# A change to a kernel

A Trainium2 kernel in raw Bass for eight cores. Each change is traced through the code before it is run; then its result is given, and at the end why.

## The inputs

From the reference program:

~~~python
D_MODEL = 1024
BATCH = 1
SEQ = 1024
DEPTH = 1
CTX_LEN = 256
GRID_W = 64
MLA_HEADS = 16
QK_NOPE = 64
QK_ROPE = 32
V_DIM = 64
Q_LORA = 256
KV_LORA = 128
ROPE_PAIRS = QK_ROPE // 4
ROPE_BASE = 10000.0
Q_BLOCK = 128
ATTN_SCALE = (QK_NOPE + QK_ROPE) ** -0.5
D_INNER = 2 * D_MODEL
SSM_HEAD_DIM = 64
SSM_HEADS = D_INNER // SSM_HEAD_DIM
SSM_GROUPS = 8
D_STATE = 128
D_CONV = 5
CHUNK = 128
CONV_DIM = D_INNER + 2 * SSM_GROUPS * D_STATE
D_FF = 4 * D_MODEL
N_MOD = 6
EPS = 1e-6
IN_SPLITS = (Q_LORA, KV_LORA, QK_ROPE, D_INNER, CONV_DIM, 2 * SSM_HEADS, D_MODEL, D_MODEL)
D_IN_PROJ = Q_LORA + KV_LORA + QK_ROPE + D_INNER + CONV_DIM + 2 * SSM_HEADS + 2 * D_MODEL
kernel_name = "hybrid_mla_ssd_dit_block"
~~~

The reference program's inputs, by name, type and shape, before any split over the cores:

~~~text
x: float32 [1, 1024, 1024]
c: float32 [1, 1024]
ctx: float32 [1, 256, 1024]
c_ctx: float32 [1024]
norm1_g: float32 [1, 1024]
norm2_g: float32 [1, 1024]
w_mod: float32 [1, 1024, 6144]
b_mod: float32 [1, 6144]
w_in: float32 [1, 1024, 8672]
q_a_g: float32 [1, 256]
w_uq: float32 [1, 256, 1536]
kv_a_g: float32 [1, 128]
w_ukv: float32 [1, 128, 2048]
qk_q_g: float32 [1, 96]
qk_k_g: float32 [1, 96]
conv_w: float32 [1, 5, 4096]
conv_b: float32 [1, 4096]
dt_bias: float32 [1, 2, 32]
a_log: float32 [1, 2, 32]
d_skip: float32 [1, 2, 32]
ssm_norm_g: float32 [1, 2048]
w_proj_a: float32 [1, 1024, 1024]
w_proj_b: float32 [1, 2048, 1024]
w_out: float32 [1, 1024, 1024]
w_mlp1: float32 [1, 1024, 4096]
w_mlp2: float32 [1, 4096, 1024]
~~~

## The kernel

This version passes the check below. Parts that the changes do not touch are left out, as marked.

~~~python
from contextlib import ExitStack
import numpy as np
import concourse.bass as bass
from concourse import mybir
F32 = mybir.dt.float32
F32R = mybir.dt.float32r
ALU = mybir.AluOpType
ACT = mybir.ActivationFunctionType
AX_X = mybir.AxisListType.X
CORES = 8
P = 128
D = 1024
KD = D // P
NLAT, NCTX = 1024, 256
NTOK = NLAT + NCTX
LT, CT = NLAT // P, NCTX // P
NT = LT + CT
OWN = CT
# ... lines 19 to 24 stand in the diff
QL, KVL = 256, 128
DI = 2 * D
SH, GROUPS, DS = 32, 8, 128
R = SH // GROUPS
HP = DI // SH
GC = DI // GROUPS
TAPS = 5
PAD = TAPS // 2
# ... lines 33 to 40 left out
COL_C = COL_B + GROUPS * DS
COL_DT = COL_C + GROUPS * DS
COL_GA = COL_DT + 2 * SH
# ... lines 44 to 47 left out
K_IDENT, K_MASKS, K_EDGE, K_SCAN = 0, P, 5 * P, 5 * P + 2 * NT * PAD
K_ALL = K_SCAN + NT * 2
def bcast(ap, *shape):
    return ap.to_broadcast([ap.shape[0], *shape])
class Chain:
    def __init__(self, eng, sem):
        self.eng, self.sem, self.n = eng, sem, 0
# ... lines 55 to 65 left out
    def sem(self, name):
        return self.nc.alloc_semaphore(name=name)
def root(pool, step, out, squares, width, minus_half):
    step(pool.tensor_scalar(squares, squares, 1.0 / width, EPS, ALU.mult, ALU.add))
    return pool.tensor_tensor(out, squares, minus_half[:, 0:out.shape[-1]], ALU.pow)
def split(eng, lo, raw, hi):
    return eng.tensor_tensor(lo, raw, hi, ALU.subtract)
# ... lines 73 to 76 left out
RANGES = tuple((t, t + 2) for t in range(0, NT, 2))
# ... lines 78 to 81 left out
def norm_in(k, block, keep, hH, hL, hown, load_more, raw, raw_in):
# ... lines 83 to 85 left out
    with ExitStack() as st:
        sb = lambda n, s, dt=F32: k.sb(st, n, s, dt)
        sem = lambda n: k.sem("n_" + n)
# ... lines 89 to 100 left out
        ps = k.banks(st, "ps_norm")
# ... lines 102 to 131 left out
        def _(pe):
# ... lines 133 to 151 left out
            def turn_rows(b):
                pe.wait_ge(row_ok, b + 1)
                if b == 0:
                    pe.wait_ge(sel_ok, 1)
                for c in range(4):
                    j = 4 * b + c
                    ins = pe.matmul(ps[:, 2, 2 * j:2 * j + 2], mrow[:, b % 2, c * P:(c + 1) * P], sel[:], start=True, stop=True)
                ins.then_inc(mod_turned, 1)
# ... lines 160 to 186 left out
        def _(dve):
# ... lines 188 to 190 left out
            dve.tensor_reduce(sel[:], ident.rearrange("p (j s) -> p s j", j=P // QUAD)[:, 0:2], AX_X, ALU.add).then_inc(sel_ok, 1)
# ... lines 192 to 209 left out
            dve.tensor_tensor(s, s, bcast(n1[:].unsqueeze(2), KD, 2), ALU.mult).then_inc(mod_ok, 1)
# ... lines 211 to 245 left out
        def rounded(act, r):
# ... lines 247 to 250 left out
            if r == own:
                act.activation(hown[:, :, PAD:PAD + P], h[:, :, OWN % 2 * P:(OWN % 2 + 1) * P], ACT.Copy).then_inc(own_ok, 1)
            if r == after:
                c0 = (OWN + 1) % 2 * P
                act.activation(hown[:, :, PAD + P:], h[:, :, c0:c0 + PAD], ACT.Copy).then_inc(own_ok, 1)
            if r == before:
                act.activation(hown[:, :, 0:PAD], h[:, :, 2 * P - PAD:], ACT.Copy).then_inc(own_ok, 1)
            act.activation(hH[:, :, columns(r)], h, ACT.Copy).then_inc(hi_ok, 1)
# ... lines 259 to 276 left out
XW_RING = 4
# ... lines 278 to 281 left out
SEG_ALL = TURN_ALL = (0, 1, 2)
# ... lines 283 to 298 left out
def ssd_params(k, st):
    sb = lambda n, s: k.sb(st, n, s)
    return ([sb(n, [P, 2 * SH]) for n in ("bias", "nega")]
            + [sb("skip2", [P, 2, SH]), sb("conv", [P, GROUPS, 4, TAPS + 1]), sb("gains", [P, GROUPS, 2]), sb("gT", [P, 3]), sb("gr", [P, ROPE])])
# ... lines 303 to 309 left out
def ssd(k, block, norm, params, par_in, keep, hH, hL, hown, cqT, ckvT, kr, uT, raw, raw_in, wH, wL):
    nc, io, last = k.nc, k.io, Handed()
# ... lines 312 to 316 left out
    scan = const[:, K_SCAN:K_ALL]
    N = NT * 2 * SH
    with ExitStack() as st:
        sb = lambda n, s, dt=F32: k.sb(st, n, s, dt)
        sem = lambda n: k.sem("s_" + n)
        xw = sb("xw", [P, XW_RING, 2 * GC])
        tk = sb("tk", [P, NT, GC + DS])
        wc = sb("wc", [P, KD, P])
        ones = sb("ones", [P, P])
        skip = sb("skip", [P, SH])
        W = sb("W", [P, NT, 2, SH])
        DT, EA = (sb(n, [P, 2, SH]) for n in ("DT", "EA"))
        DA = [sb(n, [P, 2, SH], F32R) for n in ("DAH", "DAL")]
# ... lines 330 to 334 left out
        H = sb("H", [P, 2 * GC])
        EC = sb("EC", [P, R * P])
        both = sb("both", [P, 2, R * P])
        sr = [sb(n, [P, 2, R * P], F32R) for n in ("srH", "srL")]
        cbm = ones
        xo = sb("xo_s", [P, GC])
        t1 = sb("t1", [P, 2, GC])
        xd = sb("xd", [P, GC])
        zs = sb("zs", [P, 2, GC])
        u = sb("u", [P, GC])
        ss = sb("ss_s", [P, 3, 2 * NT + 1])
        ssu = sb("ss_u", [P, 3])
        ps = k.banks(st, "ps_ssd")
        v, m, e, l, u_t, dA = (tk[:].rearrange("p t n -> p (t n)")[:, j * N:(j + 1) * N] for j in range(6))
        cs = xw[:].rearrange("p s n -> p (s n)")[:, 0:NT * KV_W].rearrange("p (t n) -> p t n", t=NT)
        cq = xw[:].rearrange("p s n -> p (s n)")[:, NT * KV_W:NT * KV_W + QL]
# ... lines 351 to 353 left out
        junk = t1[:, 0]
        wc_in, rope_in, hi_ok, lo_ok, first_used = sem("wc_in"), sem("rope_in"), sem("hi_ok"), sem("lo_ok"), sem("first_used")
        ring_mm, ring_ev, dt_ev = sem("ring_mm"), sem("ring_ev"), sem("dt_ev")
        turn_mm, turn_ev = sem("turn_mm"), sem("turn_ev")
# ... lines 358 to 364 stand in the diff
        chain_v, chain_a, chain_p = sem("chain_v"), sem("chain_a"), sem("chain_p")
        h = (hH, hL)
        w = (wH, wL)
        def piece(i, k_rows):
            return [t[:, i % FRONT_SPLIT].rearrange("p (k n) -> p k n", k=k_rows) for t in w]
        def wait_piece_used(eng, i):
            if i == 0:
                eng.wait_ge(first_used, 1)
            elif i < SMALL_ITEMS:
                eng.wait_ge(ring_mm, NT)
            elif i < SMALL_ITEMS + CQ_ITEMS:
# ... lines 376 to 379 left out
                    eng.wait_ge(ring_mm, job_of(g, j, len(SEGS) - 1) + 1)
                else:
                    eng.wait_ge(z_mm, g + 1)
        def per_head(ap, n=R):
# ... lines 384 to 389 stand in the diff
        def _(sp):
            def load(i):
                sp.wait_ge(lo_ok, i - FRONT_RAW + 1)
# ... lines 393 to 395 left out
            for g in range(GROUPS):
# ... lines 397 to 406 left out
        def _(pe):
# ... lines 408 to 425 left out
            def small():
                last = len(RANGES) - 1
                for r, (t0, t1) in enumerate(RANGES):
# ... lines 429 to 431 left out
                    for t in (t0, t1 - 1):
                        ring(t)
                        if r < last or t == t0:
                            for a, b in SMALL_PARTS[:2]:
                                small_part(t, a, b)
                        if t == t0 and r < last:
                            norm.turn_pair(r + 1)
                    norm.wait_split(pe, r)
                    if r < last:
# ... lines 441 to 459 left out
            def stream(g, ct, segs=SEG_ALL):
                i = item_of(g, ("xs0", "xs1", "B")[ct])
                pe.wait_ge(lo_ok, i + 1)
                wp = piece(i, KD)
                for seg in segs:
                    tok, width = SEGS[seg]
                    o = ring(job_of(g, ct, seg))
                    for kk in range(KD):
                        for a, b in PARTS:
                            ins = pe.matmul(o[:, 0:width], wp[a][:, kk], h[b][:, kk, tok:tok + width],
                                            start=kk == 0 and (a, b) == PARTS[0], stop=kk == KD - 1 and (a, b) == PARTS[-1])
                    ins.then_inc(ring_mm, 1)
# ... lines 472 to 477 left out
            def z_own(g):
                if g >= 1:
                    pe.wait_ge(z_ev, g)
                    pe.wait_ge(cbm_ok, g)
                for half, what in enumerate(("z0", "z1")):
# ... lines 483 to 485 left out
                    for kk in range(KD // 2):
                        k_all = half * KD // 2 + kk
                        for a, b in PARTS:
                            ins = pe.matmul(ps[:, 3, 0:GC], h[a][:, k_all, OWN * P:(OWN + 1) * P], wp[b][:, kk],
# ... lines 490 to 500 left out
            def decays():
# ... lines 502 to 504 left out
                for d, (end, own) in enumerate(((SLOW, UP), (SUP, LOW))):
                    pe.matmul(ps[:, 6 + d, 0:NT * SH], masks[:, end], three(dA)[:, :, d], start=True, stop=False)
                    pe.matmul(ps[:, 6 + d, 0:NT * SH], ones[:], three(u_t)[:, :, d], start=False, stop=True)
                    pe.matmul(ps[:, 6 + d, NT * SH:(NT + 1) * SH], masks[:, own], three(dA)[:, OWN, d], start=True, stop=True).then_inc(dec_mm, 1)
            def turn_rows(g, ct, cuts=TURN_ALL):
                what = ("xs0", "xs1", "B")[ct]
                pe.wait_ge(xb_ok, 4 * g + ct + 1)
                row = cv[:, (3 * g + ct) % 2]
                for j in cuts:
                    t0, t1_ = TURN_CUTS[j]
                    o = turn_bank(what, g, j)
                    for t in range(t0, t1_):
                        ins = pe.transpose(o[:, (t - t0) * P:(t - t0 + 1) * P], row[:, t * P:(t + 1) * P], ident)
                    ins.then_inc(turn_mm, 1)
            def state(g, begin=0, end=len(STATE_TILES)):
                if g >= 1 and begin == 0:
                    pe.wait_ge(t1_ok, g)
                for n in range(begin, end):
                    t = STATE_TILES[n]
                    if n == 0 or t in (TURN_CUTS[1][0], TURN_CUTS[2][0]):
# ... lines 525 to 546 stand in the diff
                ins.then_inc(yo_mm, 1)
            def own_y(g):
                pe.wait_ge(ec_ok, g + 1)
                pe.wait_ge(xo_ok, g + 1)
                for r in range(R):
                    ins = pe.matmul(ps[:, 7, r * P:(r + 1) * P], EC[:, r * P:(r + 1) * P], xo[:, r // 2 * P:(r // 2 + 1) * P], start=True, stop=True)
                ins.then_inc(y_mm, 1)
            def turn_u(g):
# ... lines 555 to 561 left out
            for g in range(GROUPS):
                stream(g, 0, (0, 1))
                if g >= 1:
                    turn_rows(g - 1, 2, (0, 1))
                stream(g, 0, (2,))
                if g >= 1:
                    turn_rows(g - 1, 2, (2,))
                    state(g - 1, 0, STATE_FIRST)
                stream(g, 1, (0,))
                if g >= 1:
                    state(g - 1, STATE_FIRST)
                if g >= 2:
                    turn_u(g - 2)
                stream(g, 1, (1, 2))
                if g == 0:
# ... lines 577 to 586 stand in the diff
                    z_own(g)
                c_own(g)
                if g >= 1:
                    own_y(g - 1)
                turn_rows(g, 1, (0, 1))
# ... lines 592 to 598 stand in the diff
            def hi(i):
                act.wait_ge(raw_in[i % FRONT_RAW], 16 * (i // FRONT_RAW + 1))
                if i >= FRONT_SPLIT:
                    wait_piece_used(act, i - FRONT_SPLIT)
                act.activation(wH[:, i % FRONT_SPLIT], raw[:, i % FRONT_RAW], ACT.Copy).then_inc(hi_ok, 1)
            def rows_in(g, ct, segs=SEG_ALL):
                for seg in segs:
# ... lines 606 to 610 left out
                    act.activation(pre[:, tok // P:(tok + width) // P, PAD:PAD + P],
                                   ps[:, n % 3, 0:width].rearrange("p (t n) -> p t n", n=P), ACT.Copy).then_inc(ring_ev, 1)
            def c_in(g):
                n = job_of(g, 3)
                act.wait_ge(ring_mm, n + 1)
                if g >= 1:
# ... lines 617 to 626 stand in the diff
                act.activation(row, row, ACT.Silu).then_inc(xb_ok, 1)
            def turned(*job):
                n = TURN[job]
                act.wait_ge(turn_mm, n + 1)
                return ps[:, 4 + n % 2]
            def rows_turned(g, ct, cuts=TURN_ALL):
                what = ("xs0", "xs1", "B")[ct]
                if g == 0 and ct == 0:
                    act.wait_ge(tab_ok, 1)
                if g >= 1 and ct == 0:
                    act.wait_ge(xd_ok, g)
                if g >= 1 and ct == 2:
                    act.wait_ge(st_mm, len(STATE_TILES) * g)
                for j in cuts:
                    t0, t1_ = TURN_CUTS[j]
                    o = turned(what, g, j)
                    act.activation(tk[:, t0:t1_, ct * P:(ct + 1) * P], o[:, 0:(t1_ - t0) * P].rearrange("p (t n) -> p t n", n=P),
                                   ACT.Copy).then_inc(turn_ev, 1)
# ... lines 645 to 650 left out
            def compressed_norm():
                step(act.activation(junk, cq, ACT.Square, accum_out=ss[:, 0, 2 * NT:]))
                for cols, width in ((slice(0, NT), KVL), (slice(NT, 2 * NT), ROPE), (slice(2 * NT, 2 * NT + 1), QL)):
                    step(act.activation(ss[:, 1, cols], ss[:, 0, cols], ACT.Ln, bias=eps[:], scale=1.0 / width))
                act.activation(ss[:, 2], ss[:, 1], ACT.Exp, scale=-0.5).then_inc(rs_c, 1)
            def compressed_out():
                for j in range(3):
                    o = turned("ckv", 0, j)
                    n_kv = min(4, NT - 4 * j)
                    ins = act.activation(ckvT[:, 4 * j * P:(4 * j + n_kv) * P], o[:, 0:n_kv * P], ACT.Copy, scale=gT[:, 2:3])
                    for c in range(4 - n_kv):
                        ins = act.activation(cqT[:, c], o[:, (n_kv + c) * P:(n_kv + c + 1) * P], ACT.Copy, scale=gT[:, c:c + 1])
                    ins.then_inc(turn_ev, 1)
            def tables():
                for d in range(2):
                    act.wait_ge(dec_mm, d + 1)
                    act.activation(W[:, :, d], ps[:, 6 + d, 0:NT * SH].rearrange("p (c h) -> p c h", c=NT), ACT.Exp)
                    act.activation(EA[:, d], ps[:, 6 + d, NT * SH:(NT + 1) * SH], ACT.Exp).then_inc(act_ok, 1)
            def own_decay(g):
                act.wait_ge(seg_mm, g + 1)
                if g >= 1:
                    act.wait_ge(y_mm, g)
                act.activation(EC[:], ps[:, 7], ACT.Exp).then_inc(e_ok, 1)
            def masked(g):
# ... lines 675 to 678 left out
                for part in range(2):
                    for d in range(2):
                        mask = masks[:, (UP, LOW)[d]]
                        for r in range(R):
                            ins = act.activation(sr[part][:, d, r * P:(r + 1) * P], mask, ACT.Copy, scale=DA[part][:, d, g * R + r:g * R + r + 1].bitcast(F32))
                ins.then_inc(sr_ok, 1)
# ... lines 685 to 694 left out
            def z_in(g):
# ... lines 696 to 698 left out
                act.activation(zs[:, g % 2], ps[:, 3, 0:GC], ACT.Silu).then_inc(z_ev, 1)
# ... lines 700 to 722 left out
            act.activation(cq, ps[:, JOB_CQ % 3, 0:QL], ACT.Copy).then_inc(ring_ev, 1)
# ... lines 724 to 730 left out
            for g in range(GROUPS):
# ... lines 732 to 746 left out
                if g >= 2:
                    u_out(g - 2)
                rows_in(g, 1, (1, 2))
# ... lines 750 to 760 stand in the diff
                    hi(item_of(g + 1, "xs0"))
                c_in(g)
                rows_turned(g, 1, (0, 1))
                z_in(g)
                rows_turned(g, 1, (2,))
                if g + 1 < GROUPS:
# ... lines 767 to 773 left out
            last.rows_turned, last.own_decay, last.own_norm, last.u_out, last.state_out = rows_turned, own_decay, own_norm, u_out, state_out
        @block.vector
        def _(dve):
            step = Chain(dve, chain_v)
            four = lambda a: a.rearrange("p (c d h) -> p c d h", c=NT, d=2)
            def small_out(t):
# ... lines 780 to 782 left out
                dve.tensor_tensor(v[:, t * 2 * SH:(t + 1) * 2 * SH], o[:, KV_W:KV_W + 2 * SH], bias[:], ALU.add).then_inc(dt_ev, 1)
            def tables_first():
# ... lines 785 to 792 left out
                dve.tensor_tensor(skip[:], skip2[:, 0], skip2[:, 1], ALU.add)
                dve.wait_ge(act_ok, 2)
                step(dve.tensor_scalar(u_t, e, 1.0, -1.0, ALU.add, ALU.add))
                step(dve.tensor_scalar(v, u_t, 0.0, None, ALU.is_equal))
                step(dve.tensor_tensor(u_t, u_t, v, ALU.add))
                step(dve.reciprocal(u_t, u_t))
                dve.wait_ge(act_ok, 3)
                step(dve.tensor_tensor(l, l, v, ALU.add))
                step(dve.tensor_tensor(l, l, e, ALU.mult))
                step(dve.tensor_tensor(l, l, u_t, ALU.mult))
                step(dve.tensor_tensor(m, l, m, ALU.add))
                step(dve.tensor_tensor(dA.rearrange("p (c h) -> p c h", c=NT), m.rearrange("p (c h) -> p c h", c=NT),
                                       bcast(nega[:].unsqueeze(1), NT, 2 * SH), ALU.mult))
                step(dve.tensor_tensor(per_head(e, 2 * NT), per_head(dA, 2 * NT), bcast(scan.unsqueeze(2), 2 * NT, SH), ALU.mult))
                step(dve.memset(u_t, 0.0))
                total, over = four(e), four(u_t)
                fwd = [t for t in reversed(STATE_TILES)]
                bwd = [t for t in STATE_TILES if t > OWN] + [0, 1]
                for n in range(1, len(STATE_TILES)):
                    for d, order in enumerate((fwd, bwd)):
                        ins = dve.tensor_tensor(over[:, order[n], d], over[:, order[n - 1], d], total[:, order[n - 1], d], ALU.add)
# ... lines 814 to 817 left out
            def compressed_scale():
                dve.wait_ge(rs_c, 1)
                dve.tensor_tensor(cs[:, :, 0:KVL], cs[:, :, 0:KVL], bcast(ss[:, 2, 0:NT].unsqueeze(2), NT, KVL), ALU.mult)
                dve.tensor_scalar(cq, cq, ss[:, 2, 2 * NT:], None, ALU.mult).then_inc(sc_ok, 1)
                step(dve.tensor_tensor(kr[:], cs[:, :, KVL:], bcast(ss[:, 2, NT:2 * NT].unsqueeze(2), NT, ROPE), ALU.mult))
                step(dve.tensor_tensor(kr[:], kr[:], bcast(gr[:].unsqueeze(1), NT, ROPE), ALU.mult))
# ... lines 824 to 826 left out
                for hf in range(2):
                    step(dve.tensor_tensor(halves(kb)[:, :, hf], halves(kr[:, CT:])[:, :, 1 - hf], halves(rope[:, 1])[:, :, hf], ALU.mult))
                step(dve.tensor_tensor(kr[:, CT:], ka, kb, ALU.add))
            def tables_last():
# ... lines 831 to 837 stand in the diff
                    if g >= 1:
                        dve.wait_ge(yo_mm, g)
                    out, tap_at = cvC[:], lambda j: preC[:, j:j + P]
                else:
# ... lines 842 to 848 left out
                cw = conv[:, g, ct]
                step(dve.tensor_scalar(out, tap_at(0), cw[:, 0:1], cw[:, TAPS:TAPS + 1], ALU.mult, ALU.add))
                for tap in range(1, TAPS):
                    ins = dve.scalar_tensor_tensor(out, tap_at(tap), cw[:, tap:tap + 1], out, ALU.mult, ALU.add)
# ... lines 853 to 858 stand in the diff
                    dve.wait_ge(ec_ok, g)
                dve.tensor_copy(cbm[:], ps[:, 3, GC:GC + P]).then_inc(cbm_ok, 1)
            def own_coefficients(g):
                dve.wait_ge(cbm_ok, g + 1)
                dve.wait_ge(e_ok, g + 1)
                dve.wait_ge(mix_ok, g + 1)
                step(dve.tensor_tensor(EC[:], EC[:], both[:, 0], ALU.mult))
                dve.tensor_tensor(per_head(EC[:]), per_head(EC[:]), bcast(cbm[:].unsqueeze(1), R, P), ALU.mult).then_inc(ec_ok, 1)
# ... lines 867 to 869 left out
                for d in range(2):
                    ins = dve.tensor_tensor(per_head(t1[:, d]), per_head(ps[:, 6, d * GC:(d + 1) * GC]),
                                            bcast(EA[:, d, g * R:(g + 1) * R].unsqueeze(2), R, HP), ALU.mult)
                ins.then_inc(t1_ok, 1)
            def own_gated(g):
# ... lines 875 to 879 left out
                dve.tensor_tensor(quads(u[:]), y_cols(ps[:, 7]), quads(xd[:]), ALU.add).then_inc(y_read, 1)
                dve.wait_ge(y_read, g + 1)
                dve.wait_ge(z_ev, g + 1)
                dve.tensor_tensor(u[:], u[:], zs[:, g % 2], ALU.mult).then_inc(u_ok, 1)
            def own_scaled(g):
# ... lines 885 to 901 left out
            dve.memset(pre[:, 1, PAD + P:], 0.0).then_inc(pads, 1)
            tables_first()
            compressed_scale()
# ... lines 905 to 910 stand in the diff
                convolve(g, 1)
                if g >= 1:
                    own_coefficients(g - 1)
                convolve(g, 2)
                if g >= 1:
                    own_gated(g - 1)
# ... lines 917 to 923 stand in the diff
            def lo(i):
                pool.wait_ge(hi_ok, i + 1)
                split(pool, wL[:, i % FRONT_SPLIT], raw[:, i % FRONT_RAW], wH[:, i % FRONT_SPLIT]).then_inc(lo_ok, 1)
            def halos(g, ct):
# ... lines 928 to 930 left out
                last, first, n = slice(P, P + PAD), slice(PAD, 2 * PAD), NT - 1
                pool.tensor_tensor(pre[:, CT + 1:, 0:PAD], pre[:, CT:n, last], edge[:, 0, CT + 1:], ALU.mult)
                pool.tensor_tensor(pre[:, CT, 0:PAD], pre[:, n, last], edge[:, 0, CT], ALU.mult)
                pool.tensor_tensor(pre[:, 1, 0:PAD], pre[:, 0, last], edge[:, 0, 1], ALU.mult)
# ... lines 935 to 941 left out
            def weighted(g):
                for j in range(3):
                    pool.wait_ge(turn_ev, TURN["xs1", g, j] + 1)
                pool.wait_ge(tab_ok, 1)
                for n, t in enumerate(STATE_TILES):
# ... lines 947 to 953 stand in the diff
                    ins.then_inc(xw_ok, 1)
            def own_x(g):
                if g >= 1:
                    pool.wait_ge(y_mm, g)
                own = per_head(tk[:, OWN, 0:GC])
                pool.tensor_copy(xo[:], tk[:, OWN, 0:GC]).then_inc(xo_ok, 1)
                if g >= 1:
                    pool.wait_ge(y_read, g)
                pool.tensor_tensor(per_head(xd[:]), own, bcast(skip[:, g * R:(g + 1) * R].unsqueeze(2), R, HP), ALU.mult).then_inc(xd_ok, 1)
            def mixed(g):
                if g >= 1:
                    pool.wait_ge(ec_ok, g)
                for d in range(2):
                    ins = pool.tensor_tensor(per_head(both[:, d]), bcast(DT[:, d, g * R:(g + 1) * R].unsqueeze(2), R, P),
                                             bcast(masks[:, (UP, LOW)[d]].unsqueeze(1), R, P), ALU.mult)
                step(ins)
                pool.tensor_tensor(both[:, 0], both[:, 0], both[:, 1], ALU.add).then_inc(mix_ok, 1)
            def own_sum(g):
                pool.wait_ge(t1_ok, g + 1)
                pool.wait_ge(xd_ok, g + 1)
                step(pool.tensor_tensor(xd[:], xd[:], t1[:, 0], ALU.add))
                pool.tensor_tensor(xd[:], xd[:], t1[:, 1], ALU.add).then_inc(s2_ok, 1)
            def own_root(g):
                pool.wait_ge(usq_ok, g + 1)
                root(pool, step, ssu[:, 1:2], ssu[:, 0:1], GC, keep["minus_half"]).then_inc(rs_ok, 1)
            lo(0)
            lo(1)
            for r in range(1, len(RANGES)):
                norm.root_pair(r)
            for i in range(SMALL_ITEMS, SMALL_ITEMS + CQ_ITEMS + 3):
                lo(i)
            for g in range(GROUPS):
# ... lines 986 to 991 left out
                lo(item_of(g, "z0"))
# ... lines 993 to 995 left out
                lo(item_of(g, "z1"))
# ... lines 997 to 999 left out
                if g + 1 < GROUPS:
                    lo(item_of(g + 1, "xs0"))
                halos_c(g)
                if g + 1 < GROUPS:
                    lo(item_of(g + 1, "xs1"))
                    lo(item_of(g + 1, "B"))
            last.weighted, last.own_x, last.mixed, last.own_sum, last.own_root = weighted, own_x, mixed, own_sum, own_root
        def wait_streams(eng):
            eng.wait_ge(z_mm, GROUPS)
        def wait_ring(eng):
            eng.wait_ge(ring_ev, job_of(GROUPS - 1, 3) + 1 - NT)
        def wait_over(eng):
            eng.wait_ge(turn_ev, TURN["u", GROUPS - 1, 0] + 1)
        def wait_own_x(eng):
            eng.wait_ge(xd_ok, GROUPS)
        last.wait_own_x = wait_own_x
        last.wait_streams, last.wait_ring, last.wait_over = wait_streams, wait_ring, wait_over
# ... lines 1017 to 1029 left out
def pair_jobs(p):
    ahead = [("proj", p + AHEAD, j) for j in range(NT // 2)] if p + AHEAD < PAIRS else [None] * (NT // 2)
    turns = [("turn", p + 1, h, j) for h in range(2) for j in range(3)] if p + 1 < PAIRS else [None] * 6
# ... lines 1033 to 1051 left out
def attention(k, block, mixer, keep, cqT, ckvT, kr, attT, modrows, tail_raw, tail_in):
# ... lines 1053 to 1055 left out
    with ExitStack() as st:
        sb = lambda n, s, dt=F32: k.sb(st, n, s, dt)
        sem = lambda n: k.sem("a_" + n)
# ... lines 1059 to 1078 left out
        ps = k.banks(st, "ps_a")
# ... lines 1080 to 1115 left out
        def _(sp):
            mixer.wait_streams(sp)
# ... lines 1118 to 1122 left out
            mixer.wait_over(sp)
# ... lines 1124 to 1133 left out
        def _(pe):
# ... lines 1135 to 1207 left out
            g = GROUPS - 1
            mixer.wait_ring(pe)
            q_proj(0)
            q_proj(1)
            mixer.own_decays(g)
            mixer.turn_rows(g, 2)
            mixer.state(g, 0, STATE_FIRST)
            q_proj(2)
            mixer.state(g, STATE_FIRST)
            mixer.turn_u(g - 1)
# ... lines 1218 to 1223 stand in the diff
            mixer.own_y(g)
            pe.wait_ge(q_ok, 1)
            for j in range(HEADS // 4):
# ... lines 1227 to 1230 left out
            mixer.turn_u(g)
            for j in range(NT // 2):
                if j == 3:
                    mixer.wait_over(pe)
# ... lines 1235 to 1257 left out
        def projected(eng, copy, p, j, sem_ev):
            o = taken(eng, "proj", p, j).rearrange("p (t n) -> p t n", t=2)
            tiles = slice(2 * j, 2 * j + 2)
# ... lines 1261 to 1267 left out
        def _(act):
            step = Chain(act, chain_a)
            g = GROUPS - 1
            mixer.wait_streams(act)
            def q_out(j):
                act.activation(qv[:, j * 512:(j + 1) * 512], taken(act, "q", j), ACT.Copy).then_inc(ev_a, 1)
            q_out(0)
            q_out(1)
            mixer.rows_turned(g, 2)
            mixer.own_decay(g)
            act.activation(ckv[0][:], ckvT[:], ACT.Copy).then_inc(hi_ok, 1)
            act.wait_ge(wkv_in, 16)
            act.activation(wkv[0][:].rearrange("p a n -> p (a n)"), wkv_raw, ACT.Copy).then_inc(hi_ok, 1)
# ... lines 1281 to 1303 left out
            def q_turned(j):
                o = taken(act, "qturn", j)
                act.activation(QT[0:QKD, 4 * j:4 * j + 4], o[0:QKD].rearrange("p (h n) -> p h n", h=4), ACT.Copy, scale=gT[0:QKD, 0:1]).then_inc(ev_a, 1)
            def key_turned(p, h, j):
                o = taken(act, "turn", p, h, j)
                t0, t1 = SCORE_CUTS[j]
                act.activation(KT[0:QKD, p % 2, h, t0 * P:t1 * P], o[0:QKD, 0:(t1 - t0) * P], ACT.Copy, scale=gT[0:QKD, 1:2]).then_inc(ev_a, 1)
# ... lines 1311 to 1317 left out
            def late_product(n, i):
# ... lines 1319 to 1322 left out
                act.activation(prod[:, i], late[:, x % LATE_RING, 0], ACT.Copy, scale=act_c[:, 2 * i, 0:1]).then_inc(prod_ok, 1)
# ... lines 1324 to 1369 left out
        def _(dve):
            step = Chain(dve, chain_v)
            g = GROUPS - 1
            mixer.wait_streams(dve)
# ... lines 1374 to 1381 left out
            def q_reduce():
# ... lines 1383 to 1385 left out
                dve.tensor_reduce(ssq[:, 0, HEADS:], rows2[:, :, NOPE:], AX_X, ALU.add).then_inc(qred_ok, 1)
            rows = qv.rearrange("p (h x) -> p h x", h=HEADS)
            rot = rows[:, :, NOPE:]
            def q_scale_rotated():
                dve.wait_ge(qrs_ok, 1)
                dve.wait_ge(par_in, 48)
                step(dve.tensor_tensor(rot, rot, bcast(ssq[:, 0, HEADS:].unsqueeze(2), HEADS, ROPE), ALU.mult))
                step(dve.tensor_tensor(rot, rot, bcast(gr[:].unsqueeze(1), HEADS, ROPE), ALU.mult))
            def q_scale():
                dve.tensor_tensor(qa, rot, bcast(rope[:, 0].unsqueeze(1), HEADS, ROPE), ALU.mult)
                halves = lambda a: a.rearrange("p h (x e y) -> p h x e y", x=2, e=2)
                table = rope[:, 1].rearrange("p (x e y) -> p x e y", x=2, e=2)
                for x in range(2):
                    for e in range(2):
                        ins = dve.tensor_tensor(halves(qb)[:, :, x, e], halves(rot)[:, :, x, 1 - e], bcast(table[:, x, e].unsqueeze(1), HEADS, ROPE // 4), ALU.mult)
                step(ins)
                dve.tensor_tensor(rows[:, :, 0:NOPE], rows[:, :, 0:NOPE], bcast(ssq[:, 0, 0:HEADS].unsqueeze(2), HEADS, NOPE), ALU.mult)
                dve.tensor_tensor(rot, qa, qb, ALU.add).then_inc(q_ok, 1)
                dve.wait_ge(q_ok, 1)
            def key_reduce(p):
# ... lines 1406 to 1408 left out
                dve.tensor_reduce(ssk[:, 0], sq[:].rearrange("p (n x) -> p n x", x=NOPE), AX_X, ALU.add).then_inc(red_ok, 1)
# ... lines 1410 to 1427 left out
            def late_product(n, i):
                x = LATE_ITEMS * n + i
                dve.wait_ge(prod_ok, x + 1)
                dve.scalar_tensor_tensor(prod[:, i], late[:, x % LATE_RING, 1], act_c[:, 2 * i + 1, 0:1], prod[:, i], ALU.mult, ALU.add).then_inc(both_ok, 1)
            def late_row(n):
# ... lines 1433 to 1435 left out
                dve.tensor_tensor(modrows[:, n], o, modrows[:, n], ALU.add).then_inc(ev_v, 1)
# ... lines 1437 to 1443 left out
                    if AEMPTY[AJOB[(name, *which)]][0] == "v":
                        mine[name](*which)
            q_reduce()
# ... lines 1447 to 1452 stand in the diff
            key_reduce(1)
            mixer.own_gated(g)
            dve.wait_ge(lo_v, 1)
            dve.memset(vst[:, :, :, 1].rearrange("p s t x -> p (s t) x"), 1.0).then_inc(one_ok, 1)
            mixer.own_scaled(g)
            mixer.wait_own_x(dve)
# ... lines 1459 to 1464 left out
            mixer.wait_over(dve)
# ... lines 1466 to 1494 left out
        def _(pool):
            g = GROUPS - 1
            step = Chain(pool, chain_p)
            mixer.mixed(g)
            mixer.own_root(g - 1)
            mixer.weighted(g)
            mixer.own_x(g)
# ... lines 1502 to 1510 left out
            def key_scale(p):
# ... lines 1512 to 1514 left out
                pool.tensor_tensor(kst[:].rearrange("p t h x -> p (t h) x")[:, :, 0:NOPE], kn[:, p % KN_RING].rearrange("p t h x -> p (t h) x"),
                                   bcast(ssk[:, 1].unsqueeze(2), 2 * NT, NOPE), ALU.mult).then_inc(kst_ok, 1)
            def late_part(n):
                if n >= 1:
                    pool.wait_ge(job_mm, AJOB["late", n - 1] + 1)
                for i in range(1, LATE_ITEMS):
# ... lines 1521 to 1523 left out
                    pool.tensor_tensor(part, prod[:, 0] if i == 1 else part, prod[:, i], ALU.add).then_inc(part_ok, 1)
            pool.wait_ge(qred_ok, 1)
            mixer.wait_own_x(pool)
# ... lines 1527 to 1572 left out
def tail(k, block, mixer, att, keep, hown, uT, attT, modrows, raw_kept, raw_in):
# ... lines 1574 to 1576 left out
    with ExitStack() as st:
        sb = lambda n, s, dt=F32: k.sb(st, n, s, dt)
        sem = lambda n: k.sem("e_" + n)
# ... lines 1580 to 1594 left out
        ps = k.banks(st, "ps_e")
# ... lines 1596 to 1616 left out
        def _(sp):
# ... lines 1618 to 1625 left out
            for half in range(HALVES):
                cols = slice(half * 512, half * 512 + 512)
                sp.wait_ge(out_ok, half + 1)
                sp.dma_start(io["out"][:, cols], x1[:, cols]).then_inc(stored, 16)
# ... lines 1630 to 1709 left out
        def _(act):
            next_hi = 0
            def hi_to(upto):
                nonlocal next_hi
                while next_hi < min(upto, len(TAIL)):
# ... lines 1715 to 1718 left out
                    act.activation(w[:, n % TAIL_SPLIT, 0], raw(n), ACT.Copy).then_inc(hi_ok, 1)
# ... lines 1720 to 1722 left out
            def turned_hi(n, dst, bank):
                act.wait_ge(turned, n + 1)
                act.activation(dst, ps[:, bank].rearrange("p (j n) -> p j n", n=P), ACT.Copy).then_inc(thi, 1)
            def first_hi(x):
# ... lines 1727 to 1730 left out
                if x == 0:
                    att.wait_keys_used(act)
                    act.activation(ho[0][:], hown[:, :, PAD:PAD + P], ACT.Copy).then_inc(st_hi, 1)
# ... lines 1734 to 1739 left out
            mixer.wait_over(act)
            act.activation(at[0][:], attT[:], ACT.Copy).then_inc(st_hi, 1)
            for g, name in enumerate(("ga", "gb")):
                for half in range(HALVES):
# ... lines 1744 to 1746 left out
                    if (name, half) == ("ga", 1):
                        act.activation(uu[0][:], uT[:], ACT.Copy).then_inc(st_hi, 1)
# ... lines 1749 to 1776 left out
        def _(dve):
# ... lines 1778 to 1805 left out
            for half in range(HALVES):
# ... lines 1807 to 1809 left out
                cols = slice(half * 512, half * 512 + 512)
# ... lines 1811 to 1816 left out
            for half in range(HALVES):
                lo_before("wb", half, 7)
                done(dve, "wb", half, 7)
                cols = slice(half * 512, half * 512 + 512)
                step(dve.tensor_tensor(sig[:, 2 + half], ps[:, 6 + half], sig[:, 2 + half], ALU.mult))
                dve.tensor_tensor(mg[:, cols], mg[:, cols], sig[:, 2 + half], ALU.add).then_inc(mg_ok, 1)
# ... lines 1823 to 1827 left out
            for half in range(HALVES):
                lo_before("wo", 0, 3) if half == 0 else lo_to(TAIL["wo", 1, 3] + NORM_AHEAD)
                done(dve, "wo", half, 3)
                cols = slice(half * 512, half * 512 + 512)
                step(dve.tensor_tensor(x1[:, cols], ps[:, 2 + half], gate1[:, cols], ALU.mult))
                dve.tensor_tensor(x1[:, cols], x1[:, cols], xo[:, cols], ALU.add).then_inc(x1_ok, 1)
            for half in range(HALVES):
                cols = slice(half * 512, half * 512 + 512)
# ... lines 1836 to 1838 left out
            for half in range(HALVES):
                cols = slice(half * 512, half * 512 + 512)
                dve.scalar_tensor_tensor(mg[:, cols], mg[:, cols], ss[:, 2:3], shift2[:, cols], ALU.mult, ALU.add).then_inc(xn_ok, 1)
# ... lines 1842 to 1858 left out
            for half in range(HALVES):
                cols = slice(half * 512, half * 512 + 512)
                step(dve.tensor_tensor(mg[:, cols], ps[:, 4 + half], gate2[:, cols], ALU.mult))
                dve.tensor_tensor(x1[:, cols], x1[:, cols], mg[:, cols], ALU.add).then_inc(out_ok, 1)
# ... lines 1863 to 1868 left out
def build(nc, io):
    k = Ctx(nc, io)
    with ExitStack() as top:
# ... lines 1872 to 1878 left out
        with nc.Block() as block:
            with ExitStack() as st:
# ... lines 1881 to 1885 left out
                mixer = ssd(k, block, norm, params, params_in, keep, hH, hL, hown, cqT, ckvT, kr, uT, raw, raw_in, wH, wL)
# ... lines 1887 to 1894 left out
def _constants(core):
# ... lines 1896 to 1901 left out
    scan = np.zeros((NT, 2), np.float32)
# ... lines 1903 to 1907 left out
    flat = np.concatenate([edge.ravel(), scan.ravel()])
# ... lines 1909 to 1976 left out
def program(inputs, nc):
# ... lines 1978 to 1980 left out
    io = {n[3:]: nc.dram_tensor(n, a.shape, F32, kind="ExternalInput").ap() for n, a in maps[0].items()}
    io["out"] = nc.dram_tensor("out_0", (P, D), F32, kind="ExternalOutput").ap()
# ... lines 1983 to 1993 left out
~~~

## The check

Each version is built for the chip and then run in the instruction-level simulator with its race detector on. The run must end, and the outputs must be finite and agree with the reference within bounds. A version can fail by a data race, a semaphore race, a deadlock, NaN or inf, wrong values, a read of memory that it has not written, or a refusal by the build. The simulator fills memory that was never written with NaN and refuses most reads of bytes that still belong to an earlier tile. The race detector takes semaphore waits and drains, with what follows from them, as order. Queue order serves between TensorE's matmuls and transposes, except in the row-tile case below; on another engine it does not order a compute instruction's write after an earlier compute instruction's read, whatever the distance. It also counts as data races, when nothing orders them, two engines on one PSUM bank and 32-partition quadrant, reads included; two matmuls from different row tiles of one tiling mode into one bank and quadrant; and two Pool instructions in which different Q7 cores both read or both write the same 16 partitions, the cores being counted from each operand's start partition. A wait on an engine's compute instruction covers its earlier compute instructions. Most reads of SBUF or PSUM bytes last written under another tensor's name are refused, padding included.

## Change 1, to the kernel above

~~~diff
--- before.py
+++ after.py
@@ -19,6 +19,8 @@
 MIRRORED = CORES // 2
 BACK_ONLY = tuple(range(OWN + 1, OWN + 1 + CORES // 2))
 STATE_TILES = tuple(t for t in range(NT) if t != OWN)
+ONE_WAY = tuple(t for t in STATE_TILES if t > BACK_ONLY[-1])
+BOTH_WAYS = len(STATE_TILES) - len(ONE_WAY)
 HEADS, NOPE, ROPE, VD = 16, 64, 32, 64
 QKD = NOPE + ROPE
 PAIRS = HEADS // 2
@@ -358,7 +360,7 @@
         dve_ok, act_ok, dec_mm, tab_ok, rs_c, sc_ok, ones_ok = (
             sem(n) for n in ("dve_ok", "act_ok", "dec_mm", "tab_ok", "rs_c", "sc_ok", "ones_ok"))
         halo_ok, conv_ok, xb_ok = sem("halo_ok"), sem("conv_ok"), sem("xb_ok")
-        xw_ok, st_mm, xd_ok, xo_ok, mix_ok, sr_ok, h_ok = (sem(n) for n in ("xw_ok", "st_mm", "xd_ok", "xo_ok", "mix_ok", "sr_ok", "h_ok"))
+        xw_ok, st_mm, h_read, xd_ok, xo_ok, mix_ok, sr_ok, h_ok = (sem(n) for n in ("xw_ok", "st_mm", "h_read", "xd_ok", "xo_ok", "mix_ok", "sr_ok", "h_ok"))
         seg_mm, e_ok, cb_mm, cbm_ok, ec_ok = (sem(n) for n in ("seg_mm", "e_ok", "cb_mm", "cbm_ok", "ec_ok"))
         yo_mm, t1_ok, s2_ok, y_mm, y_read, u_ok = (sem(n) for n in ("yo_mm", "t1_ok", "s2_ok", "y_mm", "y_read", "u_ok"))
         usq_ok, rs_ok, un_ok, z_mm, z_ev, pads = sem("usq_ok"), sem("rs_ok"), sem("un_ok"), sem("z_mm"), sem("z_ev"), sem("pads")
@@ -384,6 +386,9 @@
             return ap.rearrange("p (r x) -> p r x", r=n)
         def y_cols(ap):
             return ap.rearrange("p (a q x) -> p a q x", a=R // 2, x=HP)[:, :, 0:4:3]
+        def one_way(t):
+            j = ONE_WAY.index(t)
+            return ps[:, 3, 0:GC] if j == 0 else ps[:, 7, (j - 1) * GC:j * GC]
         def group_heads(tab, g):
             return tab[:, :, g * R:(g + 1) * R]
         @block.sync
@@ -525,22 +530,35 @@
                         j = [a <= t < b for a, b in TURN_CUTS].index(True)
                         pe.wait_ge(turn_ev, TURN["B", g, j] + 1)
                     pe.wait_ge(xw_ok, len(STATE_TILES) * g + n + 1)
-                    lo = GC if t in BACK_ONLY else 0
-                    pe.matmul(ps[:, 6, lo:2 * GC], tk[:, t, GC:], xw[:, (len(STATE_TILES) * g + n) % XW_RING, lo:],
-                              start=n == 0, stop=n == len(STATE_TILES) - 1).then_inc(st_mm, 1)
+                    x = xw[:, (len(STATE_TILES) * g + n) % XW_RING]
+                    if t in ONE_WAY:
+                        if t == ONE_WAY[0]:
+                            pe.wait_ge(z_ev, g + 1)
+                        if t == ONE_WAY[1]:
+                            if g == GROUPS - 1:
+                                pe.wait_ge(e_ok, g + 1)
+                            elif g >= 1:
+                                pe.wait_ge(y_read, g)
+                        pe.matmul(one_way(t), tk[:, t, GC:], x[:, GC:], start=True, stop=True).then_inc(st_mm, 1)
+                    else:
+                        lo = GC if t in BACK_ONLY else 0
+                        pe.matmul(ps[:, 6, lo:2 * GC], tk[:, t, GC:], x[:, lo:], start=n == 0, stop=n == BOTH_WAYS - 1).then_inc(st_mm, 1)
             def own_decays(g):
                 pe.wait_ge(sr_ok, g + 1)
                 if g >= 1:
                     pe.wait_ge(y_read, g)
+                if g < GROUPS - 1:
+                    pe.wait_ge(h_ok, g + 1)
                 for part in range(2):
                     for d in range(2):
                         ins = pe.matmul(ps[:, 7], ends[:, d], sr[part][:, d], start=part == d == 0, stop=part == d == 1)
                 ins.then_inc(seg_mm, 1)
-            def own_states(g):
+            def own_products(g):
                 pe.wait_ge(xb_ok, 4 * g + 4)
                 if g >= 1:
                     pe.wait_ge(cbm_ok, g)
                 pe.matmul(ps[:, 3, GC:GC + P], cv[:, (3 * g + 2) % 2, OWN * P:(OWN + 1) * P], cvC[:], start=True, stop=True).then_inc(cb_mm, 1)
+            def own_states(g):
                 pe.wait_ge(h_ok, g + 1)
                 for d in range(2):
                     ins = pe.matmul(ps[:, 6, d * GC:(d + 1) * GC], cvC[:], H[:, d * GC:(d + 1) * GC], start=True, stop=True)
@@ -577,10 +595,12 @@
                     turn_compressed()
                     decays()
                 if g >= 1:
+                    own_products(g - 1)
+                turn_rows(g, 0, (0, 1))
+                stream(g, 2, (0,))
+                if g >= 1:
                     own_decays(g - 1)
                     own_states(g - 1)
-                turn_rows(g, 0, (0, 1))
-                stream(g, 2, (0,))
                 turn_rows(g, 0, (2,))
                 stream(g, 2, (1, 2))
                 if g == GROUPS - 1:
@@ -592,7 +612,7 @@
                 if g < GROUPS - 1:
                     z_own(g)
                 turn_rows(g, 1, (2,))
-            last.turn_rows, last.state, last.own_decays, last.own_states, last.own_y, last.turn_u = turn_rows, state, own_decays, own_states, own_y, turn_u
+            last.turn_rows, last.state, last.own_decays, last.own_products, last.own_states, last.own_y, last.turn_u = turn_rows, state, own_decays, own_products, own_states, own_y, turn_u
         @block.scalar
         def _(act):
             step = Chain(act, chain_a)
@@ -617,10 +637,10 @@
                     act.wait_ge(conv_ok, 4 * g)
                 act.activation(preC[:], ps[:, n % 3, 0:TPAD], ACT.Copy).then_inc(ring_ev, 1)
             def state_out(g):
-                act.wait_ge(st_mm, len(STATE_TILES) * (g + 1))
+                act.wait_ge(st_mm, len(STATE_TILES) * g + BOTH_WAYS)
                 if g >= 1:
                     act.wait_ge(yo_mm, g)
-                act.activation(H[:], ps[:, 6], ACT.Copy).then_inc(h_ok, 1)
+                act.activation(H[:], ps[:, 6], ACT.Copy).then_inc(h_read, 1)
             def silu(g, ct):
                 act.wait_ge(conv_ok, 4 * g + ct + 1)
                 row = cv[:, (3 * g + ct) % 2] if ct < 3 else cvC[:]
@@ -750,11 +770,11 @@
                 hi(item_of(g, "z1"))
                 if g == 0:
                     tables()
-                if g >= 1:
-                    own_decay(g - 1)
                 rows_turned(g, 0, (0, 1))
                 silu(g, 1)
                 rows_in(g, 2, (0,))
+                if g >= 1:
+                    own_decay(g - 1)
                 rows_turned(g, 0, (2,))
                 rows_in(g, 2, (1, 2))
                 if g + 1 < GROUPS:
@@ -831,7 +851,9 @@
                 dve.wait_ge(act_ok, 5)
                 flat = W[:].rearrange("p c d h -> p (c d h)")
                 step(dve.tensor_tensor(flat, flat, m, ALU.mult))
-                dve.tensor_tensor(per_head(flat, 2 * NT), per_head(flat, 2 * NT), bcast(scan.unsqueeze(2), 2 * NT, SH), ALU.mult).then_inc(tab_ok, 1)
+                step(dve.tensor_tensor(per_head(flat, 2 * NT), per_head(flat, 2 * NT), bcast(scan.unsqueeze(2), 2 * NT, SH), ALU.mult))
+                turns = slice(ONE_WAY[0], ONE_WAY[-1] + 1)
+                dve.tensor_tensor(W[:, turns, 1], W[:, turns, 1], W[:, turns, 0], ALU.add).then_inc(tab_ok, 1)
             def convolve(g, ct):
                 dve.wait_ge(halo_ok, 4 * g + ct + 1)
                 if ct == 3:
@@ -853,6 +875,16 @@
                     if tap < TAPS - 1:
                         step(ins)
                 ins.then_inc(conv_ok, 1)
+            def states_summed(g):
+                dve.wait_ge(st_mm, len(STATE_TILES) * (g + 1))
+                dve.wait_ge(h_read, g + 1)
+                for t in ONE_WAY:
+                    for d in range(2):
+                        cols = slice(d * GC, (d + 1) * GC)
+                        ins = dve.scalar_tensor_tensor(H[:, cols], one_way(t), scan[:, 2 * t + d:2 * t + d + 1], H[:, cols], ALU.mult, ALU.add)
+                    if t != ONE_WAY[-1]:
+                        step(ins)
+                ins.then_inc(h_ok, 1)
             def own_masked(g):
                 dve.wait_ge(cb_mm, g + 1)
                 if g >= 1:
@@ -905,6 +937,7 @@
             for g in range(GROUPS):
                 convolve(g, 0)
                 if g >= 1:
+                    states_summed(g - 1)
                     own_masked(g - 1)
                 else:
                     tables_last()
@@ -917,7 +950,7 @@
                 convolve(g, 3)
                 if g >= 1:
                     own_scaled(g - 1)
-            last.own_masked, last.own_coefficients, last.own_gated, last.own_scaled = own_masked, own_coefficients, own_gated, own_scaled
+            last.states_summed, last.own_masked, last.own_coefficients, last.own_gated, last.own_scaled = states_summed, own_masked, own_coefficients, own_gated, own_scaled
         @block.gpsimd
         def _(pool):
             step = Chain(pool, chain_p)
@@ -947,7 +980,7 @@
                     x = len(STATE_TILES) * g + n
                     if x >= XW_RING:
                         pool.wait_ge(st_mm, x - XW_RING + 1)
-                    d0 = 1 if t in BACK_ONLY else 0
+                    d0 = 1 if t in BACK_ONLY + ONE_WAY else 0
                     for d in range(d0, 2):
                         ins = pool.tensor_tensor(per_head(xw[:, x % XW_RING, d * GC:(d + 1) * GC]), per_head(tk[:, t, 0:GC]),
                                                  bcast(W[:, t, d, g * R:(g + 1) * R].unsqueeze(2), R, HP), ALU.mult)
@@ -1218,6 +1251,7 @@
             pe.wait_ge(lo_v, 1)
             for j in range(NT // 2):
                 proj(0, j)
+            mixer.own_products(g)
             mixer.own_states(g)
             for j in range(NT // 2):
                 proj(1, j)
@@ -1447,6 +1481,7 @@
             empty([("proj", 0, j) for j in range(NT // 2)])
             q_scale_rotated()
             key_reduce(0)
+            mixer.states_summed(g)
             mixer.own_masked(g)
             mixer.own_coefficients(g)
             q_scale()
~~~

### Trace

1. Hunks in order.
- Constants: STATE_TILES split into ONE_WAY and BOTH_WAYS.
- New semaphore `h_read`.
- `one_way(t)` maps to bank 3 columns 0:256 or to bank 7.
- `state`: one-way products go to banks 3 and 7; new waits on `z_ev`, `e_ok`, `y_read`.
- `own_decays`: `h_ok` wait for g<7.
- `own_states` split; the bank 3 product becomes `own_products`.
- PE loop order and export.
- `state_out`: smaller `st_mm` count, increments `h_read`.
- ACT `own_decay` moved later.
- W: direction 0 added into direction 1 for the one-way tiles.
- New DVE `states_summed`, called in the loop and in attention.
- Pool `weighted`: d0=1 for ONE_WAY.
- Attention PE: `own_products(g)` before `own_states(g)`.

2. Constants. OWN=2 and NT=10, so BACK_ONLY=(3,4,5,6). STATE_TILES=(0,1,3,4,5,6,7,8,9), nine items. ONE_WAY=(7,8,9) and BOTH_WAYS=6. The first six trips (n=0..5) are tiles 0,1,3,4,5,6, so `stop=n == BOTH_WAYS - 1` falls on tile 6, and trips 6,7,8 are the one-way tiles. With GC=256, tile 7 goes to bank 3 columns 0:256, tile 8 to bank 7 columns 0:256 and tile 9 to bank 7 columns 256:512. `start=True` for tile 9 clears the bits of bank 7 and not tile 8's data, as the Trainium skill's PSUM page states, and nothing accumulates there. Fine.

3. Values. Is W direction 1 right after the sum? W is multiplied by scan first, then `W[:, turns, 1] + W[:, turns, 0]` over tiles 7..9. If one of the two scan entries is 0, the sum is the live one, and `scan[:, 2*t+d]` routes the product to the right half of H. The scan fill is left out; the names and the rule t > 6 agree with tiles lying on one side of the own tile. `scan.ravel()` of (NT,2) gives index 2t+d. The added `step` orders the W write before the sum, and `tab_ok` sits on the last write. Pool writes xw columns 256:512 for those tiles and PE reads `x[:, GC:]`, so nothing unwritten is read.

4. Operands of `scalar_tensor_tensor`: one PSUM tensor, one SBUF [P,1] scalar, one SBUF tensor, output in SBUF. At most one tensor input from PSUM is allowed, and that is kept. All are fp32 with start partition 0.

5. H. ACT writes H after `yo_mm` g and signals `h_read`. DVE waits `h_read` g+1 and `st_mm` 9(g+1). Between tiles `step(ins)` is on the d=1 operation, whose completion covers the d=0 one. The last `ins` increments `h_ok`. PE's `own_states` waits `h_ok` g+1. Closed. Bank 6: ACT reads it after tile 6, the remaining products of `state` go only to banks 3 and 7, and `own_states` writes bank 6 behind `h_ok`, which follows `h_read`.

6. Bank 7. State(g) tile 8 waits `y_read` g for 1<=g<7, so `own_gated(g-1)` has read it. ACT's `own_decay(g-1)` read lies behind it through EC. At g=0, `xw_ok` comes behind `tab_ok`, which follows `act_ok` 5 and the tables' reads. At g=7, `own_decays(7)` comes first in attention, ACT reads bank 7, then tile 8 waits `e_ok` 8. DVE then reads tiles 8 and 9. The next PE write of bank 7 is `own_decays(g)`, with `h_ok` g+1 for g<7, or `own_y(7)` behind `own_states(7)`. All ordered.

7. Bank 3, tile 7 write. It waits `z_ev` g+1, so ACT's `z_in(g)` read is done. The earlier DVE read in `own_masked(g-1)` is covered by `z_own(g)`'s `cbm_ok` g wait. `z_own(g+1)` waits `cbm_ok` g+1, which on DVE comes after `states_summed(g)`. Closed.

8. Bank 3, `own_products`. Can it write while DVE reads tile 7's product? Take g=1 in the PE loop: state(0) ends with `st_mm` 9, then `stream(1, 1, (1, 2))`, then `own_products(0)`. Its waits are `xb_ok` 4 and, only for its own g>=1, `cbm_ok` g. It writes `ps[:, 3, GC:GC + P]`, columns 256:384 of bank 3, all partitions. DVE after convolve(1,0) runs `states_summed(0)`: waits `st_mm` 9 and `h_read` 1, then reads `one_way(7)` = `ps[:, 3, 0:GC]`, the same bank and quadrants. Neither wait covers `own_products(0)`, which comes after tile 9's increment.

9. Does something indirect put the DVE read first? The DVE increments after `states_summed(0)` that other engines wait on are `h_ok` 1, `cbm_ok` 1 and `conv_ok` 6. `own_products(0)` comes before PE's waits on `h_ok` 1 (in `own_decays`). `xb_ok` 4 comes from silu(0,3), behind `conv_ok` 4. The ring is three deep by `n % 3`, so stream(1,1) segment 2 needs the evacuation of stream(1,0) segment 2, which is ACT's rows_in(1,0), not convolve(1,1). `turn_u` is not yet called at g=1. The raw pieces come through `lo_ok` from Pool, and Pool's printed waits name nothing after `states_summed(0)`. `cbm_ok` 1 cannot stand in: `own_masked(0)` itself waits `cb_mm` 1, produced by `own_products(0)`, so PE cannot wait for it there. No printed line orders the pair in either direction.

10. Middle trip g=4: `own_products(3)` waits `xb_ok` 16 and `cbm_ok` 3; `states_summed(3)` is after `cbm_ok` 3 on DVE. Still open. Last: in attention PE does proj(0,j), then `own_products(7)`, waiting `xb_ok` 32 and `cbm_ok` 7. DVE empties proj 0 jobs, then `q_scale_rotated`, `key_reduce(0)`, `states_summed(7)`. Emptying precedes the read, so it gives no order either. The later `own_states(7)` wait on `h_ok` comes after the write.

11. Deadlock. PE `own_decays(g-1)` needs `h_ok` g: convolve(g,0), state and `h_read`, all earlier on their queues. DVE `own_masked(g-1)` needs `cb_mm` g from `own_products`, which waits on neither. ACT's `own_decay(g-1)` now follows `rows_in(g, 2, (0,))`, and PE issues that stream before `own_decays(g-1)`. silu(g,1) needs convolve(g,1), behind `own_masked`. No cycle.

12. Weighing. Space is unchanged and the values look sound. The fault is PE writing bank 3 against DVE reading bank 3 without order, from group 0 onward; different columns do not help, since the PSUM page guards by bank and quadrant. The added `h_ok` wait protects bank 7 only and comes after the bank 3 write. Left-out `ring` and piece waits could matter but would have to name a DVE event after the sum. The forecast is a data race reported as a PSUM bank conflict.

Verdict before the run: it fails with a data race (chance of passing: 10 in 100).

### Result

The version failed with a data race.

~~~text
PsumBankConflict: PSUM bank conflict (core 0): DVE READ(ps_ssd) and the earlier PE WRITE(ps_ssd) both use PSUM bank 3, partitions 0-31, and nothing orders them: the earlier instruction is PE instruction #842 and engine DVE is only synchronized with PE instructions through #793.
Prior Instruction I-1201 :  PE Matmult wait:S[s_xb_ok]>=4 out=[dt.float32@ps_ssd_set+1792:[[4096, 128], [1, 128]]] in=[dt.float32@cvC_set:[[128, 128], [1, 128]], dt.float32@cv_set+256:[[2560, 128], [1, 128]]] start_tensor_calc=True stop_tensor_calc=True tile_size=(128, 128) tile_position=(0, 0)  update:S[s_cb_mm]++1
Current Instruction I-4713 : DVE TensorScalarPtr wait:S[s_h_read]>=1 out=[dt.float32@H_set:[[512, 128], [1, 256]]] in=[dt.float32@ps_ssd_set+1536:[[4096, 128], [1, 256]], dt.float32@const_set+694:[[700, 128], [1, 1]], dt.float32@H_set:[[512, 128], [1, 256]]] op0=AluOpType.mult reverse0=False op1=AluOpType.add reverse1=False apply_transpose=False is_tensor_scalar_addr=False is_scalar_tensor_tensor=True is_tensor_tensor_scan=False negate_second_output=False 
~~~

## Trying a fix

Steps 8 and 9 found this: the PE write at ps_ssd+1792 waits only `xb_ok` 4, and DVE reads ps_ssd+1536 in the same bank 3, synchronized with PE through #793, not #842. `own_products` must wait for `h_ok` g+1, in the loop and in attention alike.

~~~diff
--- before.py
+++ after.py
@@ -555,4 +555,5 @@
                 ins.then_inc(seg_mm, 1)
             def own_products(g):
+                pe.wait_ge(h_ok, g + 1)
                 pe.wait_ge(xb_ok, 4 * g + 4)
                 if g >= 1:
~~~

`h_ok` g+1 sits on the last sum, so all DVE reads of banks 3 and 7 precede the write. No cycle is visible: the sum needs `convolve(g, 0)`, products already issued and `h_read`, while `own_masked`, which needs `cb_mm`, follows it. In attention `own_states(g)` waited for the same count directly afterwards. The place of `state_out` is likely ahead of `own_decay`; that, and unprinted attention banks that could hide a second conflict, are the remaining risk. Chance of passing: 84 in 100.

The patched version passed the check.

The pass bears out that the missing wait was the whole failure; the patched version was not run on a chip. It cures the fault and keeps the change, giving up the overlap of `own_products` with the sum. The waits on `h_ok` in `own_states` and `own_decays` now add nothing. The forecast's "all DVE reads of banks 3 and 7 precede the write" is false: `own_masked(g)` and `own_gated(g)` read them later. Its "the sum needs `convolve(g, 0)`" has the wrong group: in the loop `states_summed(g)` stands behind `convolve(g + 1, 0)`, and in attention behind no convolution of a later group. That closes no cycle, since the version ran to its end. The place of `state_out` was a guess.

## Why change 1 failed

The rule is in the Trainium skill's PSUM page: a TensorE write collides with a VectorE read per bank and quadrant, disjoint columns included. Before the change DVE's only printed read of `ps_ssd` bank 3 was `own_masked`, held by `cb_mm` before it and `cbm_ok` after it. On a chip an overlap of the two raises the error, and the colliding read mostly returns wrong data; that overlap was not run.

The trace in hindsight. Steps 8 and 9 decided it: group 0's pair is exactly the pair reported. Step 9 is false in "The DVE increments after `states_summed(0)` that other engines wait on are `h_ok` 1, `cbm_ok` 1 and `conv_ok` 6": `ec_ok` 1, awaited by Pool's `mixed(1)` and PE's `own_y(0)`, is one more, and `t1_ok` 1 and `y_read` 1 are others, all without effect here. For the same reason its "Pool's printed waits name nothing after `states_summed(0)`" is false: `mixed(1)` waits for `ec_ok` 1 and `own_sum(0)` for `t1_ok` 1. Step 9 also rested on left-out ring and piece waits; the message's "nothing orders them" settles that they give no order. Step 3's scan values rested on left-out lines; the patched version, which keeps that arithmetic and passed, settles them. Step 10's later groups were not reported separately. No second fault showed.

To carry over. When results are parked in a PSUM bank for another engine to read later, list every following access to that bank and quadrant by an engine other than the reader, other columns included, and find for each one that comes after the read an order behind the last read, by a direct wait or through other waits.
